# A change to a kernel

A Trainium2 kernel in Tile. Each change is traced through the code before it is run; then its result is given, and at the end why.

## The inputs

From the reference program:

~~~python
D_MODEL = 1024
BATCH = 1
SEQ = 128
DEPTH = 1
DEC_BATCH = 1
DEC_SEQ = 1024
PAST_LEN = 128
GRID_W = 64
N_FOURIER_GROUPS = 4
FOURIER_GROUP = D_MODEL // 8
D_FOURIER = N_FOURIER_GROUPS * FOURIER_GROUP
N_HEADS = 8
QK_NOPE = D_MODEL // 16
QK_ROPE = D_MODEL // 32
V_DIM = D_MODEL // 16
Q_RANK = D_MODEL // 4
KV_RANK = D_MODEL // 8
D_ATTN = N_HEADS * V_DIM
ROPE_THETA = 10000.0
EPS = 1e-6
Q_BLOCK = 128
SPLITS = (D_FOURIER, D_FOURIER, Q_RANK, KV_RANK, QK_ROPE, D_ATTN, D_MODEL, D_MODEL)
D_IN = 2 * D_FOURIER + Q_RANK + KV_RANK + QK_ROPE + D_ATTN + 2 * D_MODEL
kernel_name = 'fnet_mla_gated_hybrid_dit_step'
_drawn_inputs = setup_inputs
def setup_inputs(seed: int = 0) -> dict:
    key = jax.random.key(seed)
    ks = jax.random.split(key, 20)
    f32 = jnp.float32
    def nrm(k, shape, scale=1.0):
        return jax.random.normal(k, shape, dtype=f32) * scale
    return {
        'x_prompt': nrm(ks[0], (BATCH, SEQ, D_MODEL)),
        'x_sample': nrm(ks[1], (DEC_BATCH, DEC_SEQ, D_MODEL)),
        'cache_ckv': nrm(ks[2], (DEC_BATCH, DEPTH, PAST_LEN, KV_RANK)),
        'cache_krope': nrm(ks[3], (DEC_BATCH, DEPTH, PAST_LEN, QK_ROPE)),
        'c': nrm(ks[4], (DEC_BATCH, D_MODEL)),
        'c_ctx': nrm(ks[5], (D_MODEL,)),
        'w_ada': nrm(ks[6], (DEPTH, D_MODEL, 3 * D_MODEL), 0.5 * D_MODEL ** -0.5),
        'b_ada': nrm(ks[7], (DEPTH, 3 * D_MODEL), 0.02),
        'w_in': nrm(ks[8], (DEPTH, D_MODEL, D_IN), D_MODEL ** -0.5),
        'q_norm_g': 1.0 + nrm(ks[9], (DEPTH, Q_RANK), 0.02),
        'w_uq': nrm(ks[10], (DEPTH, Q_RANK, N_HEADS * (QK_NOPE + QK_ROPE)), Q_RANK ** -0.5),
        'kv_norm_g': 1.0 + nrm(ks[11], (DEPTH, KV_RANK), 0.02),
        'w_ukv': nrm(ks[12], (DEPTH, KV_RANK, N_HEADS * (QK_NOPE + V_DIM)), KV_RANK ** -0.5),
        'w_f_out': nrm(ks[13], (DEPTH, D_FOURIER, D_MODEL), D_FOURIER ** -0.5),
        'w_a_out': nrm(ks[14], (DEPTH, D_ATTN, D_MODEL), D_ATTN ** -0.5),
        'w_out': nrm(ks[15], (DEPTH, D_MODEL, D_MODEL), D_MODEL ** -0.5),
        'final_norm_g': 1.0 + nrm(ks[16], (D_MODEL,), 0.02),
    }
def setup_inputs(seed=0):
    import zlib
    import numpy as np
    out = dict(_drawn_inputs(seed))
    spreads = {}
    factors = {'cache_ckv': 8.0,
     'cache_krope': 8.0,
     'q_norm_g': 8.0,
     'w_uq': 3.951,
     'final_norm_g': 2.857}
    for name, (base, spread) in spreads.items():
        noise = np.random.default_rng([zlib.crc32(name.encode()), seed]).standard_normal(out[name].shape)
        drawn = base * np.exp(spread * noise) if base else spread * noise
        out[name] = __import__('jax').numpy.asarray(drawn.astype(out[name].dtype))
    for name, factor in factors.items():
        out[name] = (out[name] * factor).astype(out[name].dtype)
    return out
~~~

## The kernel

This version passes the check below.

~~~python
from contextlib import ExitStack
import numpy as np
import concourse.bass as bass
import concourse.tile as tile
from concourse import mybir
from concourse._compat import with_exitstack
F32 = mybir.dt.float32
F32R = mybir.dt.float32r
I32 = mybir.dt.int32
AF = mybir.ActivationFunctionType
ALU = mybir.AluOpType
AX = mybir.AxisListType
D = 1024
P = 128
KD = 8
NL = 1024
NT = 1152
CH = 384
NH = 8
EPS = 1e-6
NU = 39
NF = 3
@with_exitstack
def kernel_body(ctx: ExitStack, tc: tile.TileContext, a: dict):
    nc = tc.nc
    pe, act, dve, pool = nc.tensor, nc.scalar, nc.vector, nc.gpsimd
    cpool = ctx.enter_context(tc.tile_pool(name="cpool", bufs=1))
    upool = ctx.enter_context(tc.tile_pool(name="upool", bufs=NU))
    hpool = ctx.enter_context(tc.tile_pool(name="hpool", bufs=4))
    spool = ctx.enter_context(tc.tile_pool(name="spool", bufs=4))
    psum = ctx.enter_context(tc.tile_pool(name="psum", bufs=1, space=bass.MemoryType.PSUM))
    dram = ctx.enter_context(tc.tile_pool(name="dram", bufs=1, space=bass.MemoryType.DRAM))
    cnt = [0]
    def nm(s):
        cnt[0] += 1
        return f"{s}_{cnt[0]}"
    def U(shape, dt=F32, s="u"):
        return upool.tile(shape, dt, tag="u", name=nm(s))
    def H(shape, dt=F32, s="h"):
        return hpool.tile(shape, dt, tag="h", name=nm(s))
    def S(shape, dt=F32, tag="s1k", bufs=4, s="s"):
        return spool.tile(shape, dt, tag=tag, bufs=bufs, name=nm(s))
    def C(shape, dt=F32, s="c"):
        n = nm(s)
        return cpool.tile(shape, dt, tag=n, name=n)
    def MM():
        return psum.tile([P, 512], F32, tag="mm", bufs=8, name=nm("mm"))
    def hi_pool(out, x):
        pool.tensor_scalar(out=out, in0=x, scalar1=1.0, scalar2=1.0, op0=ALU.mult, op1=ALU.mult)
    def lo_dve(out, x, hi):
        dve.tensor_tensor(out=out, in0=x, in1=hi.bitcast(F32), op=ALU.subtract)
    def mm3(out, lh, ll, rh, rl, start, stop, after=False):
        i = pe.matmul(out, lh, rh, start=start, stop=False)
        if after:
            tc.keep_in_program_order(i)
        pe.matmul(out, lh, rl, start=False, stop=False)
        pe.matmul(out, ll, rh, start=False, stop=stop)
    def rsqrt(out, ms, n):
        av = S([P, n], tag="rs", bufs=10)
        dve.tensor_scalar(out=av, in0=ms, scalar1=EPS, scalar2=None, op0=ALU.add)
        g = S([P, n], I32, tag="rs", bufs=10)
        dve.tensor_scalar(out=g, in0=av.bitcast(I32), scalar1=1, scalar2=None, op0=ALU.logical_shift_right)
        g2 = S([P, n], I32, tag="rs", bufs=10)
        dve.tensor_scalar(out=g2, in0=g, scalar1=-1.0, scalar2=float(0x5F3759DF), op0=ALU.mult, op1=ALU.add)
        y = g2.bitcast(F32)
        for i in range(4):
            t = S([P, n], tag="rs", bufs=10)
            dve.tensor_tensor(out=t, in0=y, in1=av, op=ALU.mult)
            t2 = S([P, n], tag="rs", bufs=10)
            dve.scalar_tensor_tensor(out=t2, in0=t, scalar=-0.5, in1=y, op0=ALU.mult, op1=ALU.mult)
            yn = out if i == 3 else S([P, n], tag="rs", bufs=10)
            dve.scalar_tensor_tensor(out=yn, in0=t2, scalar=1.5, in1=y, op0=ALU.add, op1=ALU.mult)
            y = yn
    ident = C([P, P])
    nc.sync.dma_start(ident, a["ident"])
    hot = C([P, 2])
    nc.sync.dma_start(hot, a["hot"])
    early = U([P, 274], s="early")
    nc.sync.dma_start(early, a["early"])
    cT = early[:, 0:256]
    bcol = early[:, 256:272]
    sel = early[:, 272:274]
    wut = []
    for g in range(4):
        w = U([P, D], s="wut")
        nc.sync.dma_start(w, a["w_uT"][g])
        wut.append(w)
    CS = U([P, 6, P], F32R, "cs")
    pool.dma_start(CS, a["chan"])
    def load_x(t):
        x = U([P, D], s="x")
        src = a["x_sample"][t * P : (t + 1) * P, :] if t < 8 else a["x_prompt"]
        nc.sync.dma_start(x, src)
        return x
    xt = [load_x(t) for t in range(9)]
    sg = U([P, 256], s="sg")
    act.activation(sg, cT, AF.Sigmoid)
    cs = C([P, 8, 32])
    dve.tensor_tensor(out=cs.rearrange("p a b -> p (a b)"), in0=cT, in1=sg, op=ALU.mult)
    dve.tensor_scalar(out=bcol[:, 8:16], in0=bcol[:, 8:16], scalar1=1.0, scalar2=None, op0=ALU.add)
    def ada_rows(parts, kper, n):
        ps = MM()
        for k in range(8):
            g = k % 4
            pe.matmul(
                ps[32 * g : 32 * g + 32, 0:n],
                cs[:, k, :],
                parts[k // kper][:, k % kper, :],
                start=(k < 4),
                stop=(k >= 4),
                tile_position=(0, 32 * g),
            )
        ada = U([P, n], s="ada")
        act.copy(ada, ps[:, 0:n])
        return ada
    WPh, WPl = [], []
    wuh, wul = [], []
    for g in range(4):
        h, l = U([P, D], F32R, "wuh"), U([P, D], F32R, "wul")
        hi_pool(h, wut[g])
        lo_dve(l, wut[g], h)
        wuh.append(h)
        wul.append(l)
    def perm(dst, src, op):
        sv = src.rearrange("p (g c) -> p g c", c=P)
        op(dst[:, 0:256].rearrange("p (g c) -> p g c", c=64), sv[:, :, 0:64])
        op(dst[:, 256:260].rearrange("p (g c) -> p g c", c=1), sv[:, :, 64:65])
        op(dst[:, 260:512].rearrange("p (g c) -> p g c", c=63), sv[:, :, 65:128])
    def wprime(k):
        if k % 2 == 0:
            WPh.append(U([P, 2, 512], F32R, "wph"))
            WPl.append(U([P, 2, 512], F32R, "wpl"))
        ps = MM()
        for g in range(4):
            sl = slice(k * P, (k + 1) * P)
            mm3(ps[:, g * P : (g + 1) * P], wuh[g][:, sl], wul[g][:, sl], CS[:, 0, :], CS[:, 1, :], True, True)
        f = U([P, 512], F32, "wpf")
        perm(f, ps, act.copy)
        h = WPh[k // 2][:, k % 2, :]
        hi_pool(h, f)
        lo_dve(WPl[k // 2][:, k % 2, :], f, h)
    xT = [U([P, NT], F32, "xT") for _ in range(8)]
    ms_x = C([P, 9])
    rs_x = C([P, 9])
    for c in range(3):
        for j in range(3):
            t = 3 * c + j
            junk = S([P, D], mybir.dt.bfloat16, tag="junk", bufs=1)
            act.activation(junk, xt[t], AF.Square, scale=1.0 / 32.0, accum_out=ms_x[:, t : t + 1])
        for k in (range(3 * c, 3 * c + 3) if c < 2 else range(6, 8)):
            wprime(k)
        rsqrt(rs_x[:, 3 * c : 3 * c + 3], ms_x[:, 3 * c : 3 * c + 3], 3)
        for j in range(3):
            t = 3 * c + j
            dve.tensor_scalar(out=xt[t], in0=xt[t], scalar1=rs_x[:, t : t + 1], scalar2=None, op0=ALU.mult)
        for k in range(8):
            ps = MM()
            for j in range(3):
                pe.transpose(ps[:, j * P : (j + 1) * P], xt[3 * c + j][:, k * P : (k + 1) * P], ident)
            if k % 2:
                dve.tensor_copy(xT[k][:, c * CH : (c + 1) * CH], ps[:, :CH])
            else:
                act.copy(xT[k][:, c * CH : (c + 1) * CH], ps[:, :CH])
    xt = None
    shift = C([P, 8, 2])
    scale1 = C([P, 8, 2])
    xv = C([P, 8, 3])
    hTh, hTl = [], []
    acc = [MM() for _ in range(4)]
    accc = MM()
    for f in range(8):
        parts = []
        for q in range(2):
            w = U([P, 4, 256], s="wada")
            nc.sync.dma_start(w, a["w_ada"][f, q])
            parts.append(w)
        ada = ada_rows(parts, 4, 256)
        pt = MM()
        for b in range(2):
            pe.matmul(pt[:, 2 * b : 2 * b + 2], ada[:, b * P : (b + 1) * P], sel, start=True, stop=True)
        dve.tensor_tensor(out=shift[:, f, :], in0=pt[:, 0:2], in1=bcol[:, f : f + 1].to_broadcast([P, 2]), op=ALU.add)
        dve.tensor_tensor(out=scale1[:, f, :], in0=pt[:, 2:4], in1=bcol[:, 8 + f : 9 + f].to_broadcast([P, 2]), op=ALU.add)
        hf = xT[f]
        for lo, hi, m in ((0, NL, 0), (NL, NT, 1)):
            dve.tensor_scalar(
                out=hf[:, lo:hi], in0=hf[:, lo:hi],
                scalar1=scale1[:, f, m : m + 1], scalar2=shift[:, f, m : m + 1],
                op0=ALU.mult, op1=ALU.add,
            )
        fo = U([P, 2, 512], F32, "fo")
        pool.tensor_tensor(out=fo[:, 0, 1:512], in0=hf[:, 1:512], in1=hf[:, 1023:512:-1], op=ALU.add)
        pool.tensor_tensor(out=fo[:, 1, 1:512], in0=hf[:, 1:512], in1=hf[:, 1023:512:-1], op=ALU.subtract)
        dve.tensor_copy(fo[:, 0, 0:1], hf[:, 0:1])
        dve.memset(fo[:, 1, 0:1], 0.0)
        foh, fol = U([P, 2, 512], F32R, "foh"), U([P, 2, 512], F32R, "fol")
        act.copy(foh, fo)
        lo_dve(fol, fo, foh)
        hh, hl = U([P, NT], F32R, "hTh"), U([P, NT], F32R, "hTl")
        act.copy(hh, hf)
        lo_dve(hl, hf, hh)
        hTh.append(hh)
        hTl.append(hl)
        act.copy(xv[:, f, 0:1], hf[:, 512:513])
        hv = hf[:, 0:NL].rearrange("p (n two) -> p n two", two=2)
        junk = S([P, 512], mybir.dt.bfloat16, tag="junk", bufs=1)
        for e in range(2):
            act.activation(junk, hv[:, :, e], AF.Copy, accum_out=xv[:, f, 1 + e : 2 + e])
        wh, wl = WPh[f // 2][:, f % 2, :], WPl[f // 2][:, f % 2, :]
        for nt in range(4):
            sl = slice(nt * P, (nt + 1) * P)
            for e, cols in ((0, slice(0, 260)), (1, slice(260, 512))):
                mm3(acc[nt][:, cols], foh[:, e, sl], fol[:, e, sl], wh[:, cols], wl[:, cols],
                    f == 0 and e == 0, f == 7 and e == 1, after=(f == 0))
        mm3(accc, hh[:, NL:NT], hl[:, NL:NT], wh, wl, f == 0, f == 7)
    hxh, hxl = U([P, 8, P], F32R, "hxh"), U([P, 8, P], F32R, "hxl")
    xw = C([P, 8, 2])
    dve.tensor_copy(xw[:, :, 0:1], xv[:, :, 0:1])
    dve.tensor_tensor(out=xw[:, :, 1:2], in0=xv[:, :, 1:2], in1=xv[:, :, 2:3], op=ALU.subtract)
    xz = U([P, 8, P], F32, "xz")
    pool.memset(xz, 0.0)
    dve.tensor_copy(xz[:, :, 0:96:32], xw[:, :, 0:1].to_broadcast([P, 8, 3]))
    dve.tensor_copy(xz[:, :, 96:97], xw[:, :, 1:2])
    hi_pool(hxh, xz)
    lo_dve(hxl, xz, hxh)
    accx = MM()
    for k in range(8):
        mm3(accx[:, 0:260], hxh[:, k, :], hxl[:, k, :], WPh[k // 2][:, k % 2, 0:260], WPl[k // 2][:, k % 2, 0:260], k == 0, k == 7)
    def split_w(src, shape):
        raw = U(shape, F32, "wr")
        nc.sync.dma_start(raw, src)
        wh = U(shape, F32R, "wh")
        hi_pool(wh, raw)
        wl = U(shape, F32R, "wl")
        lo_dve(wl, raw, wh)
        return wh, wl
    def load_in(i):
        return split_w(a["w_in"][i], [P, 8, P])
    def proj(w, c):
        wh, wl = w
        ps = MM()
        sl = slice(c * CH, (c + 1) * CH)
        for k in range(8):
            mm3(ps[:, :CH], wh[:, k, :], wl[:, k, :], hTh[k][:, sl], hTl[k][:, sl], k == 0, k == 7)
        return ps
    def gated(w, out):
        for c in range(3):
            ps = proj(w, c)
            s = H([P, CH], s="sz")
            act.activation(s, ps[:, :CH], AF.Sigmoid)
            dve.tensor_tensor(out=out[:, c * CH : (c + 1) * CH], in0=ps[:, :CH], in1=s, op=ALU.mult)
    def load_r(src, shape):
        t = U(shape, F32R, "dft")
        pool.dma_start(t, src)
        return t
    wn = load_in(0)
    PQ = []
    C64 = U([P, 2, 5, 97], F32R, "c64")
    zer = U([P, 2, 5, 97], F32, "zer")
    pool.memset(zer, 0.0)
    hi_pool(C64, zer)
    for i in range(5):
        t = U([P, 2, 512], F32R, "pq")
        tq = t[:, :, 256:512].rearrange("p e (g c) -> p e g c", c=64)
        hi_pool(tq[:, :, :, 0], zer[:, 0, 0:2, 0:4])
        if i < 4:
            src = acc[i]
        else:
            src = U([P, 512], F32, "pqc")
            act.activation(src, accc, AF.Copy, scale=1.0 / 128.0)
        sq = src[:, 260:512].rearrange("p (g c) -> p g c", c=63)
        act.copy(t[:, 0, 0:256], src[:, 0:256])
        act.copy(tq[:, 0, :, 1:64], sq)
        act.copy(C64[:, 0, i, 0:97:32], src[:, 256:260])
        lo_dve(t[:, 1, 0:256], src[:, 0:256], t[:, 0, 0:256])
        lo_dve(tq[:, 1, :, 1:64], sq, tq[:, 0, :, 1:64])
        lo_dve(C64[:, 1, i, 0:97:32], src[:, 256:260], C64[:, 0, i, 0:97:32])
        PQ.append(t)
    ALT = U([P, 512], F32R, "alt")
    pool.dma_start(ALT, a["alt"])
    Xm = U([P, 353], F32R, "xm")
    Xf = U([P, 353], F32, "xf")
    pool.memset(Xf, 0.0)
    act.copy(Xf[:, 0:256], accx[:, 0:256])
    act.copy(Xf[:, 256:353:32], accx[:, 256:260])
    hi_pool(Xm, Xf)
    lo_dve(Xm[32:64, :], Xf[32:64, :], Xm[32:64, :])
    zf = []
    for m in range(4):
        w = wn
        wn = load_in((1, 2, 3, 16)[m])
        z = U([P, NT], F32, "zf")
        gated(w, z)
        zf.append(z)
    pcol = MM()
    pe.matmul(pcol[:, 0:2], Xf[:, 0:128], hot, start=True, stop=True)
    pe.matmul(pcol[:, 2:4], Xf[:, 128:256], hot, start=True, stop=True)
    pe.matmul(pcol[0:97, 4:6], Xf[:, 256:353], hot, start=True, stop=True)
    col = C([P, 6])
    dve.tensor_copy(col[:, 0:4], pcol[:, 0:4])
    dve.tensor_copy(col[0:97, 4:6], pcol[0:97, 4:6])
    pas, pbs, p64 = [MM(), MM()], [MM(), MM()], MM()
    for q in range(2):
        ch, cl, sh, sl_ = [load_r(a["pos"][m, q], [P, 2, 512]) for m in range(4)]
        for i in range(2):
            nt = 2 * q + i
            first, last = nt == 0, nt == 3
            for p in range(2):
                qs = slice(p * P, (p + 1) * P)
                mm3(pas[p], PQ[nt][:, 0, qs], PQ[nt][:, 1, qs], ch[:, i, :], cl[:, i, :], first, False)
            mm3(p64[0:97, :], C64[:, 0, nt, :], C64[:, 1, nt, :], ch[:, i, :], cl[:, i, :], first, False)
            for p in range(2):
                qs = slice(256 + p * P, 256 + (p + 1) * P)
                mm3(pbs[p], PQ[nt][:, 0, qs], PQ[nt][:, 1, qs], sh[:, i, :], sl_[:, i, :], first, last)
    for p in range(2):
        pe.matmul(pas[p], Xm[0:96, p * P : (p + 1) * P], ALT[0:96, :], start=False, stop=True)
    pe.matmul(p64[0:97, :], Xm[0:96, 256:353], ALT[0:96, :], start=False, stop=True)
    p64c = MM()
    mm3(p64c[0:97, 0:128], C64[:, 0, 4, :], C64[:, 1, 4, :], CS[:, 2, :], CS[:, 3, :], True, True)
    a64 = U([P, 640], F32, "a64")
    act.copy(a64[0:97, 0:512], p64[0:97, :])
    act.copy(a64[0:97, 512:640], p64c[0:97, 0:128])
    fz = []
    for p in range(2):
        qs = slice(p * P, (p + 1) * P)
        ss = slice(256 + p * P, 256 + (p + 1) * P)
        pa, pb, pc = pas[p], pbs[p], MM()
        mm3(pc[:, 0:128], PQ[4][:, 0, qs], PQ[4][:, 1, qs], CS[:, 2, :], CS[:, 3, :], True, True)
        mm3(pc[:, 128:256], PQ[4][:, 0, ss], PQ[4][:, 1, ss], CS[:, 4, :], CS[:, 5, :], True, True)
        A = U([P, 640], F32, "A")
        act.copy(A[:, 0:512], pa)
        act.copy(A[:, 512:640], pc[:, 0:128])
        Ev, Fv = U([P, 640], F32, "E"), U([P, 640], F32, "F")
        dve.tensor_tensor(out=Ev[:, 0:512], in0=A[:, 0:512], in1=pb, op=ALU.subtract)
        dve.tensor_tensor(out=Fv[:, 0:512], in0=A[:, 0:512], in1=pb, op=ALU.add)
        dve.tensor_tensor(out=Ev[:, 512:640], in0=A[:, 512:640], in1=pc[:, 128:256], op=ALU.subtract)
        dve.tensor_tensor(out=Fv[:, 512:640], in0=A[:, 512:640], in1=pc[:, 128:256], op=ALU.add)
        for r in range(2):
            f = U([P, NT], F32, "f")
            z = zf[2 * p + r]
            if r == 0:
                x0, x1 = Ev, Fv
            else:
                x0, x1 = Fv, Ev
                for i in range(2):
                    g = 2 * p + i
                    act.copy(Fv[64 * i : 64 * i + 1, :], a64[32 * g : 32 * g + 1, :])
                    act.copy(Ev[64 * i : 64 * i + 1, 0:512], a64[32 * g : 32 * g + 1, 0:512])
                    act.copy(col[64 * i : 64 * i + 1, 2 * p : 2 * p + 1], col[32 * g : 32 * g + 1, 4:5])
            pool.tensor_tensor(out=f[:, 0:512], in0=x0[:, 0:512], in1=z[:, 0:512], op=ALU.mult)
            dve.tensor_tensor(out=f[:, 1023:512:-1], in0=x1[:, 1:512], in1=z[:, 1023:512:-1], op=ALU.mult)
            dve.tensor_tensor(out=f[:, 512:513], in0=col[:, 2 * p : 2 * p + 1], in1=z[:, 512:513], op=ALU.mult)
            dve.tensor_tensor(out=f[:, NL:NT], in0=x0[:, 512:640], in1=z[:, NL:NT], op=ALU.mult)
            fh, fl = U([P, NT], F32R, "fh"), U([P, NT], F32R, "fl")
            hi_pool(fh, f)
            lo_dve(fl, f, fh)
            fz.append((fh, fl))
    mf_d = dram.tile([8, P, NT], F32, name="mf_d")
    ga_d = dram.tile([8, P, NT], F32, name="ga_d")
    def load_half(name, m):
        return split_w(a[name][m], [P, 4, P])
    def merge_gate(w, m):
        gt = U([P, NT], F32, "ga")
        for c in range(3):
            pg = proj(w, c)
            act.activation(gt[:, c * CH : (c + 1) * CH], pg[:, :CH], AF.Sigmoid)
        nc.sync.dma_start(ga_d[m], gt)
    for m in range(NF):
        w = wn
        wn = load_in(17 + m if m < NF - 1 else 8)
        merge_gate(w, m)
    wg, wf = wn, load_half("w_f_out", 0)
    for m in range(8):
        mf = U([P, NT], F32, "mf")
        nxt = None
        for c in range(3):
            sl = slice(c * CH, (c + 1) * CH)
            pg = proj(wg, c)
            s = H([P, CH], s="sgf")
            act.activation(s, pg[:, :CH], AF.Sigmoid)
            ps = MM()
            for k in range(4):
                mm3(ps[:, :CH], wf[0][:, k, :], wf[1][:, k, :], fz[k][0][:, sl], fz[k][1][:, sl], k == 0, k == 3)
            dve.tensor_tensor(out=mf[:, sl], in0=ps[:, :CH], in1=s, op=ALU.mult)
            if c == 0:
                nxt = (load_in(9 + m if m < 7 else 16 + NF), load_half("w_f_out", m + 1) if m < 7 else None)
        wg, wf = nxt
        nc.sync.dma_start(mf_d[m], mf)
    fz = None
    wn = wg
    w4h, w4l = [], []
    for q in range(4):
        h, l = split_w(a["w416"][q], [P, 2, 416])
        w4h.append(h)
        w4l.append(l)
    mid = U([P, 896], s="mid")
    nc.sync.dma_start(mid[:, 0:512], a["mid"])
    nc.sync.dma_start(mid[:, 512:768], a["q_norm_g"].to_broadcast([P, 256]))
    nc.sync.dma_start(mid[:, 768:896], a["kv_norm_g"].to_broadcast([P, 128]))
    rck = mid[:, 0:256].rearrange("p (t i) -> p t i", i=32)
    rsk = mid[:, 256:512].rearrange("p (t i) -> p t i", i=32)
    gq, gkv = mid[:, 512:768], mid[:, 768:896]
    cqh = [U([P, NT], F32R, "cqh") for _ in range(2)]
    cql = [U([P, NT], F32R, "cql") for _ in range(2)]
    kvh, kvl = U([P, NT], F32R, "kvh"), U([P, NT], F32R, "kvl")
    kch, kcl = C([P, P], F32R, "kch"), C([P, P], F32R, "kcl")
    KB = [(U([P, NT], F32R, "kh"), U([P, NT], F32R, "kl")) for _ in range(2)]
    KC = [(C([P, P], F32R, "kch"), C([P, P], F32R, "kcl")) for _ in range(2)]
    def put_kv(ckvn, krd, kv_h, kv_l, kb, sl):
        pt = MM()
        pe.transpose(pt[:, 0:128], ckvn, ident)
        pe.transpose(pt[0:64, 128:256], krd, ident)
        act.copy(kv_h, pt[:, 0:128])
        lo_dve(kv_l, pt[:, 0:128], kv_h)
        for h, l in kb:
            act.copy(h[64:128, sl], pt[0:64, 128:256])
            dve.tensor_tensor(out=l[64:128, sl], in0=pt[0:64, 128:256], in1=h[64:128, sl].bitcast(F32), op=ALU.subtract)
    cc_t = S([P, P], tag="s512", bufs=4)
    nc.sync.dma_start(cc_t, a["cache_ckv"])
    ck_t = S([P, 64], tag="s256", bufs=4)
    nc.sync.dma_start(ck_t[:, 0:32], a["cache_krope"])
    nc.sync.dma_start(ck_t[:, 32:64], a["cache_krope"])
    put_kv(cc_t, ck_t, kvh[:, 1024:1152], kvl[:, 1024:1152], KB, slice(1024, 1152))
    def low_mm(c):
        pss = []
        ms = S([P, 3, 2], tag="ms", bufs=4)
        for j in range(3):
            t = 3 * c + j
            ps = MM()
            sl = slice(t * P, (t + 1) * P)
            for k in range(8):
                mm3(ps[:, 0:416], hTh[k][:, sl], hTl[k][:, sl], w4h[k // 2][:, k % 2, :], w4l[k // 2][:, k % 2, :], k == 0, k == 7)
            junk = S([P, 256], F32, tag="s1k")
            act.activation(junk, ps[:, 0:256], AF.Square, scale=1.0 / 16.0, accum_out=ms[:, j, 0:1])
            act.activation(junk[:, 0:128], ps[:, 256:384], AF.Square, scale=float(128.0 ** -0.5), accum_out=ms[:, j, 1:2])
            pss.append(ps)
        rs = S([P, 6], tag="ms", bufs=4)
        rsqrt(rs, ms.rearrange("p a b -> p (a b)"), 6)
        res = []
        for j in range(3):
            t = 3 * c + j
            ps = pss[j]
            cqn = S([P, 256], tag="s1k")
            dve.scalar_tensor_tensor(out=cqn, in0=ps[:, 0:256], scalar=rs[:, 2 * j : 2 * j + 1], in1=gq, op0=ALU.mult, op1=ALU.mult)
            ckn = S([P, P], tag="s512", bufs=4)
            dve.scalar_tensor_tensor(out=ckn, in0=ps[:, 256:384], scalar=rs[:, 2 * j + 1 : 2 * j + 2], in1=gkv, op0=ALU.mult, op1=ALU.mult)
            kd = S([P, 64], tag="s256", bufs=4)
            if t < 8:
                t1 = S([P, 2, 2, 8], tag="s128", bufs=4)
                xk = ps[:, 384:416].rearrange("p (a b i) -> p a b i", a=2, b=2)
                sn = rsk[:, t, :].rearrange("p (a b i) -> p a b i", a=2, b=2)
                for b in range(2):
                    dve.tensor_tensor(out=t1[:, :, b, :], in0=xk[:, :, 1 - b, :], in1=sn[:, :, b, :], op=ALU.mult)
                t2 = S([P, 32], tag="s128", bufs=4)
                dve.tensor_tensor(out=t2, in0=ps[:, 384:416], in1=rck[:, t, :], op=ALU.mult)
                for b in range(2):
                    dve.tensor_tensor(out=kd[:, 32 * b : 32 * b + 32], in0=t2, in1=t1.rearrange("p a b i -> p (a b i)"), op=ALU.add)
            else:
                for b in range(2):
                    act.copy(kd[:, 32 * b : 32 * b + 32], ps[:, 384:416])
                nc.sync.dma_start(a["state_ckv"], ckn)
                nc.sync.dma_start(a["state_krope"], kd[:, 0:32])
            res.append((cqn, ckn, kd))
        return res
    def low_tr(c, res):
        for j in range(3):
            t = 3 * c + j
            sl = slice(t * P, (t + 1) * P)
            cqn, ckn, kd = res[j]
            if t < 8:
                put_kv(ckn, kd, kvh[:, sl], kvl[:, sl], KB, sl)
            else:
                put_kv(ckn, kd, kch, kcl, KC, slice(0, 128))
            pt = MM()
            for k in range(2):
                pe.transpose(pt[:, k * P : (k + 1) * P], cqn[:, k * P : (k + 1) * P], ident)
            for k in range(2):
                act.copy(cqh[k][:, sl], pt[:, k * P : (k + 1) * P])
                lo_dve(cql[k][:, sl], pt[:, k * P : (k + 1) * P], cqh[k][:, sl])
    for i, m in enumerate(range(NF, 8)):
        w = wn
        wn = load_in(17 + m if m < 7 else 4)
        if i < 3:
            low = low_mm(i)
        merge_gate(w, m)
        if i < 3:
            low_tr(i, low)
    za = []
    for m in range(4):
        w = wn
        if m < 3:
            wn = load_in(5 + m)
        z = U([P, NT], F32, "za")
        gated(w, z)
        za.append(z)
    hTh = hTl = None
    wvh, wvl = split_w(a["w_uv"], [P, 512])
    V = []
    for kt in range(10):
        lh = kvh[:, kt * P : (kt + 1) * P] if kt < 9 else kch
        ll = kvl[:, kt * P : (kt + 1) * P] if kt < 9 else kcl
        ps = MM()
        mm3(ps, lh, ll, wvh, wvl, True, True)
        v = U([P, 8, P], F32R, "v")
        pv = ps.rearrange("p (h d) -> p h d", d=64)
        act.copy(v[:, :, 0:64], pv)
        lo_dve(v[:, :, 64:128], pv, v[:, :, 0:64])
        V.append(v)
    TAB = U([P, NT], F32, "tab")
    nc.sync.dma_start(TAB, a["tab"])
    SSP = [C([P, 2, 9, 3]) for _ in range(2)]
    for t in SSP:
        dve.memset(t, 0.0)
    def split_s(src, shape):
        raw = S(shape, F32, tag="s1k")
        nc.sync.dma_start(raw, src)
        wh = S(shape, F32R, tag="w1k", bufs=8)
        hi_pool(wh, raw)
        wl = S(shape, F32R, tag="w1k", bufs=8)
        lo_dve(wl, raw, wh)
        return wh, wl
    def head_weights(h):
        return split_s(a["w_uk"][h], [P, 64]), split_s(a["w_uq"][h], [P, 2, P])
    def k_chunk(h, wk, c):
        e = h % 2
        ps = MM()
        if c < 3:
            sl = slice(c * CH, (c + 1) * CH)
            n = CH
            rh, rl, kh, kl = kvh[:, sl], kvl[:, sl], KB[e][0][0:64, sl], KB[e][1][0:64, sl]
        else:
            n = P
            rh, rl, kh, kl = kch, kcl, KC[e][0][0:64, :], KC[e][1][0:64, :]
        mm3(ps[0:64, 0:n], wk[0], wk[1], rh, rl, True, True)
        act.copy(kh, ps[0:64, 0:n])
        lo_dve(kl, ps[0:64, 0:n], kh)
    def q_chunk(wq, c):
        sl = slice(c * CH, (c + 1) * CH)
        ps = MM()
        for k in range(2):
            mm3(ps[:, :CH], wq[0][:, k, :], wq[1][:, k, :], cqh[k][:, sl], cql[k][:, sl], k == 0, k == 1)
        qf = H([P, CH], s="qf")
        dve.tensor_tensor(out=qf, in0=ps[:, :CH], in1=TAB[:, sl], op=ALU.mult)
        q = U([P, 2, CH], F32R, "q")
        hi_pool(q[:, 0, :], qf)
        lo_dve(q[:, 1, :], qf, q[:, 0, :])
        return q
    def scores(h, c, j, q):
        e = h % 2
        t = 3 * c + j
        qs = slice(j * P, (j + 1) * P)
        nb = S([P, 1], tag="nb", bufs=4)
        if t == 8:
            ps = MM()
            mm3(ps[:, 0:128], q[:, 0, qs], q[:, 1, qs], KC[e][0], KC[e][1], True, True)
            dve.tensor_reduce(out=nb, in_=ps[:, 0:128], axis=AX.X, op=ALU.min)
            return [ps], nb
        pss = []
        mx = S([P, 3], tag="mx", bufs=4)
        for kc in range(3):
            ps = MM()
            sl = slice(kc * CH, (kc + 1) * CH)
            mm3(ps[:, :CH], q[:, 0, qs], q[:, 1, qs], KB[e][0][:, sl], KB[e][1][:, sl], True, True)
            dve.tensor_reduce(out=mx[:, kc : kc + 1], in_=ps[:, :CH], axis=AX.X, op=ALU.min)
            pss.append(ps)
        dve.tensor_reduce(out=nb, in_=mx, axis=AX.X, op=ALU.min)
        return pss, nb
    def exps(h, t, pss, nb):
        e = h % 2
        SS = SSP[(h // 2) % 2]
        if t == 8:
            p = S([P, P], tag="pc", bufs=2)
            act.activation(p, pss[0][:, 0:128], AF.Exp, scale=-1.0, bias=nb, accum_out=SS[:, e, 8, 0:1])
            return p
        p = U([P, NT], F32, "p")
        for kc in range(3):
            act.activation(p[:, kc * CH : (kc + 1) * CH], pss[kc][:, :CH], AF.Exp, scale=-1.0, bias=nb,
                           accum_out=SS[:, e, t, kc : kc + 1])
        return p
    class Group:
        def __init__(self, h, c, pr, osb):
            self.h, self.c, self.pr, self.osb = h, c, pr, osb
            self.nq = 3 if c < 2 else 2
            self.n = self.nq * P
            self.po = None
            self.ts = {}
        def trans(self, k3):
            n = self.n
            th = U([P, 3, CH], F32R, "th")
            tl = U([P, 3, CH], F32R, "tl")
            for i in range(3):
                kt = 3 * k3 + i
                pt = MM()
                for j in range(self.nq):
                    pe.transpose(pt[:, j * P : (j + 1) * P], self.pr[j][:, kt * P : (kt + 1) * P], ident)
                act.copy(th[:, i, 0:n], pt[:, 0:n])
                lo_dve(tl[:, i, 0:n], pt[:, 0:n], th[:, i, 0:n])
            self.ts[k3] = (th, tl)
            if k3 == 2 and self.c == 2:
                pt = MM()
                pe.transpose(pt[:, 0:P], self.pr[2], ident)
                th = S([P, P], F32R, tag="s512", bufs=4)
                tl = S([P, P], F32R, tag="s512", bufs=4)
                act.copy(th, pt[:, 0:P])
                lo_dve(tl, pt[:, 0:P], th)
                self.ts[3] = (th, tl)
        def values(self, k3):
            h, n = self.h, self.n
            if self.po is None:
                self.po = MM()
            po = self.po
            th, tl = self.ts.pop(k3)
            for i in range(3):
                kt = 3 * k3 + i
                pe.matmul(po[:, 0:n], V[kt][:, h, :], th[:, i, 0:n], start=(kt == 0), stop=False)
                pe.matmul(po[:, 0:n], V[kt][:, h, :], tl[:, i, 0:n], start=False, stop=(kt == 8))
            if k3 == 2:
                if self.c == 2:
                    th, tl = self.ts.pop(3)
                    pe.matmul(po[:, n:CH], V[9][:, h, :], th, start=True, stop=False)
                    pe.matmul(po[:, n:CH], V[9][:, h, :], tl, start=False, stop=True)
                e = h % 2
                ob = H([64, CH], s="ob")
                act.copy(ob, po[64:128, :CH])
                dve.tensor_tensor(out=self.osb[64 * e : 64 * e + 64, self.c * CH : (self.c + 1) * CH],
                                  in0=po[0:64, :CH], in1=ob, op=ALU.add)
    def finish_pair(p, osb):
        ssum = S([P, 18], tag="ms", bufs=4)
        dve.tensor_reduce(out=ssum, in_=SSP[p % 2].rearrange("p a b c -> p (a b) c"), axis=AX.X, op=ALU.add)
        rsm = S([P, 2, 9], tag="rsm", bufs=2)
        dve.reciprocal(rsm.rearrange("p a b -> p (a b)"), ssum)
        for c in range(3):
            sl = slice(c * CH, (c + 1) * CH)
            ps = MM()
            for j in range(3):
                t = 3 * c + j
                rb = S([P, 2, 64], tag="s512", bufs=4)
                dve.tensor_copy(rb, rsm[:, :, t : t + 1].to_broadcast([P, 2, 64]))
                pe.transpose(ps[:, j * P : (j + 1) * P], rb.rearrange("p a b -> p (a b)"), ident)
            dve.tensor_tensor(out=za[p][:, sl], in0=ps[:, :CH], in1=za[p][:, sl], op=ALU.mult)
            pool.tensor_tensor(out=za[p][:, sl], in0=osb[:, sl], in1=za[p][:, sl], op=ALU.mult)
    wk, wq = head_weights(0)
    for c in range(4):
        k_chunk(0, wk, c)
    qn = q_chunk(wq, 0)
    prev = None
    late = []
    osb = None
    def step_rest(k3):
        todo = list(late)
        late.clear()
        if prev is not None:
            prev.trans(k3)
            late.append((prev, k3))
        return todo
    def run_values(todo):
        for g, k3 in todo:
            g.values(k3)
            if k3 == 2 and g.c == 2 and g.h % 2 == 1:
                finish_pair(g.h // 2, g.osb)
    for h in range(NH):
        if h % 2 == 0:
            osb = U([P, NT], F32, "osb")
        for c in range(3):
            q = qn
            pr = []
            for j in range(3):
                t = 3 * c + j
                pss, nb = scores(h, c, j, q)
                todo = step_rest(j)
                pr.append(exps(h, t, pss, nb))
                run_values(todo)
                if c == 0 and j == 0 and h + 1 < NH:
                    wkn, wqn = head_weights(h + 1)
                if h + 1 < NH and t in (3, 4, 6, 7):
                    k_chunk(h + 1, wkn, {3: 0, 4: 1, 6: 2, 7: 3}[t])
                if j == 1:
                    if c < 2:
                        qn = q_chunk(wq, c + 1)
                    elif h + 1 < NH:
                        wq = wqn
                        qn = q_chunk(wq, 0)
            prev = Group(h, c, pr, osb)
    for k3 in range(3):
        run_values(step_rest(k3))
    run_values(late)
    ath, atl = [], []
    for p in range(4):
        h = U([P, NT], F32R, "ath")
        l = U([P, NT], F32R, "atl")
        hi_pool(h, za[p])
        lo_dve(l, za[p], h)
        ath.append(h)
        atl.append(l)
    mh, ml = [], []
    wn = load_half("w_a_out", 0)
    for m in range(8):
        w = wn
        if m < 7:
            wn = load_half("w_a_out", m + 1)
        ga = U([P, NT], F32, "gal")
        nc.sync.dma_start(ga, ga_d[m])
        mf = U([P, NT], F32, "mfl")
        nc.sync.dma_start(mf, mf_d[m])
        h = U([P, NT], F32R, "mh")
        l = U([P, NT], F32R, "ml")
        for c in range(3):
            sl = slice(c * CH, (c + 1) * CH)
            ps = MM()
            for k in range(4):
                mm3(ps[:, :CH], w[0][:, k, :], w[1][:, k, :], ath[k][:, sl], atl[k][:, sl], k == 0, k == 3)
            dve.tensor_tensor(out=ga[:, sl], in0=ps[:, :CH], in1=ga[:, sl], op=ALU.mult)
            pool.tensor_tensor(out=mf[:, sl], in0=mf[:, sl], in1=ga[:, sl], op=ALU.add)
            act.copy(h[:, sl], mf[:, sl])
            lo_dve(l[:, sl], mf[:, sl], h[:, sl])
        mh.append(h)
        ml.append(l)
    selb = U([P, 2, P], F32, "selb")
    nc.sync.dma_start(selb, a["selb"])
    gate = [U([P, D], F32, "gate") for _ in range(2)]
    bg = U([P, D], F32, "bg")
    nc.sync.dma_start(bg, a["b_gate"].to_broadcast([P, D]))
    for j in range(2):
        parts = []
        for q in range(4):
            w = U([P, 2, 512], s="wgate")
            nc.sync.dma_start(w, a["w_gate"][j, q])
            parts.append(w)
        ada = ada_rows(parts, 2, 512)
        for m in range(2):
            ps = MM()
            pe.matmul(ps, selb[:, m, :], ada, start=True, stop=True)
            sl = slice(j * 512, (j + 1) * 512)
            dve.tensor_tensor(out=gate[m][:, sl], in0=ps, in1=bg[:, sl], op=ALU.add)
    fg = U([P, D], F32, "fg")
    nc.sync.dma_start(fg, a["final_norm_g"].to_broadcast([P, D]))
    wo = {}
    for hf in range(2):
        for q in range(4):
            wo[hf, q] = split_w(a["w_out"][hf, q], [P, 2, 512])
    for t in range(9):
        x = load_x(t)
        g = gate[0 if t < 8 else 1]
        sl = slice(t * P, (t + 1) * P)
        for hf in range(2):
            ps = MM()
            for k in range(8):
                wh, wl = wo[hf, k // 2]
                mm3(ps, mh[k][:, sl], ml[k][:, sl], wh[:, k % 2, :], wl[:, k % 2, :], k == 0, k == 7)
            fs = slice(hf * 512, (hf + 1) * 512)
            tg = U([P, 512], F32, "tg")
            dve.tensor_tensor(out=tg, in0=ps, in1=g[:, fs], op=ALU.mult)
            pool.tensor_tensor(out=x[:, fs], in0=x[:, fs], in1=tg, op=ALU.add)
        y = U([P, D], F32, "y")
        ms = S([P, 1], tag="ms", bufs=4)
        act.activation(y, x, AF.Square, scale=1.0 / 32.0, accum_out=ms)
        rs = S([P, 1], tag="ms", bufs=4)
        rsqrt(rs, ms, 1)
        dve.scalar_tensor_tensor(out=y, in0=x, scalar=rs, in1=fg, op0=ALU.mult, op1=ALU.mult)
        dst = a["y_sample"][t * P : (t + 1) * P, :] if t < 8 else a["y_prompt"]
        nc.sync.dma_start(dst, y)
def _round12(v):
    b = np.ascontiguousarray(v, np.float32).view(np.uint32).astype(np.uint64)
    b = (b + 0x7FF + ((b >> 12) & 1)) & 0xFFFFF000
    return b.astype(np.uint32).view(np.float32)
def _hilo(v):
    h = _round12(v.astype(np.float32))
    return h, _round12((v - h.astype(np.float64)).astype(np.float32))
def _constants():
    k = {}
    k["ident"] = np.eye(P, dtype=np.float32)
    selb = np.zeros((P, 2, P), np.float32)
    for p in range(P):
        if p % 32 < 2:
            selb[p, p % 32, :] = 1.0
    k["selb"] = selb
    hot = np.zeros((P, 2), np.float32)
    hot[96, 0] = 1.0 / np.sqrt(float(NL * P))
    k["hot"] = hot
    i = np.arange(P)
    ang = 2 * np.pi * ((i[:, None] * i[None, :]) % P) / P
    cc, sc = np.cos(ang), np.sin(ang)
    mats = []
    for m in (np.concatenate([cc[:, 0:65], sc[:, 1:64]], 1), cc, sc):
        mats += list(_hilo(m))
    k["chan"] = np.ascontiguousarray(np.stack(mats, 1))
    s = 1.0 / np.sqrt(float(NL * P))
    n = np.arange(512)
    ah, al = _hilo(s * (1.0 - 2.0 * (n % 2)))
    alt = np.zeros((P, 512), np.float32)
    alt[0], alt[32], alt[64] = ah, ah, al
    k["alt"] = alt
    ang = 2 * np.pi * ((n[:, None] * n[None, :]) % NL) / NL
    mats = []
    for m in (np.cos(ang) * s, np.sin(ang) * s):
        mats += list(_hilo(m))
    k["pos"] = np.ascontiguousarray(
        np.stack([m.reshape(2, 2, P, 512).transpose(0, 2, 1, 3) for m in mats])
    )
    t = np.arange(NL)
    inv = 10000.0 ** (-np.arange(0, 16, 2) / 16.0)
    ar, ac = (t // 64)[:, None] * inv, (t % 64)[:, None] * inv
    ang = np.concatenate([ar, ar, ac, ac], 1)
    sign = np.tile(np.concatenate([-np.ones(8), np.ones(8)]), 2)
    cos, sin = np.cos(ang), np.sin(ang) * sign
    k["mid"] = np.ascontiguousarray(
        np.concatenate([v.reshape(8, P, 32).transpose(1, 0, 2).reshape(P, 256) for v in (cos, sin)], 1).astype(np.float32)
    )
    tab = np.ones((P, NT))
    tab[64:96, :NL], tab[96:128, :NL] = cos.T, sin.T
    tab[96:128, NL:] = 0.0
    k["tab"] = (tab * -(96.0 ** -0.5)).astype(np.float32)
    return k
_OUTS = [
    ("y_prompt", (P, D), (1, P, D)),
    ("y_sample", (NL, D), (1, NL, D)),
    ("state_ckv", (P, P), (1, 1, P, P)),
    ("state_krope", (P, 32), (1, 1, P, 32)),
]
def _layout(inp):
    c = np.ascontiguousarray
    r = {k: np.asarray(v) for k, v in inp.items()}
    o = {}
    o["x_sample"], o["x_prompt"] = c(r["x_sample"][0]), c(r["x_prompt"][0])
    early = np.zeros((P, 274), r["c"].dtype)
    ct = early[:, 0:256].reshape(P, 8, 32)
    ct[:, :, 0] = r["c"][0].reshape(8, P).T
    ct[:, :, 1] = r["c_ctx"].reshape(8, P).T
    early[:, 0:256] = ct.reshape(P, 256)
    b = r["b_ada"][0]
    early[:, 256:272] = b[:2048].reshape(16, P).T
    for p in range(P):
        if p % 32 < 2:
            early[p, 272 + p % 32] = 1.0
    o["early"] = early
    o["b_gate"] = c(b[2048:].reshape(1, D))
    wa = r["w_ada"][0]
    ss = np.stack([wa[:, :1024].reshape(D, 8, P), wa[:, 1024:2048].reshape(D, 8, P)], 2).reshape(2, 4, P, 8, 256)
    o["w_ada"] = c(ss.transpose(3, 0, 2, 1, 4))
    o["w_gate"] = c(wa[:, 2048:].reshape(4, 2, P, 2, 512).transpose(3, 0, 2, 1, 4))
    w = r["w_in"][0]
    o["w_uT"] = c(w[:, 0:512].T.reshape(4, P, D))
    lower = np.arange(64)
    upper = np.concatenate([[64], 128 - np.arange(1, 64)])
    order = np.concatenate([g * P + half for p in range(2) for half in (lower, upper) for g in (2 * p, 2 * p + 1)])
    big = np.concatenate([w[:, 512:1024][:, order], w[:, 1440:4000]], 1)
    o["w_in"] = c(big.reshape(8, P, 24, P).transpose(2, 1, 0, 3))
    o["w416"] = c(w[:, 1024:1440].reshape(4, 2, P, 416).transpose(0, 2, 1, 3))
    o["q_norm_g"], o["kv_norm_g"] = c(r["q_norm_g"].reshape(1, 256)), c(r["kv_norm_g"].reshape(1, P))
    o["cache_ckv"], o["cache_krope"] = c(r["cache_ckv"][0, 0]), c(r["cache_krope"][0, 0])
    wq = r["w_uq"][0].reshape(2, P, NH, 96)
    swap = np.arange(32).reshape(2, 2, 8)[:, ::-1, :].reshape(32)
    ext = np.concatenate([wq, wq[..., 64:][..., swap]], -1)
    o["w_uq"] = c(ext.transpose(2, 1, 0, 3))
    wkv = r["w_ukv"][0].reshape(P, NH, P)
    o["w_uk"] = c(wkv[:, :, :64].transpose(1, 0, 2))
    o["w_uv"] = c(wkv[:, :, 64:].reshape(P, 512))
    for n, v in (("w_f_out", r["w_f_out"][0][order]), ("w_a_out", r["w_a_out"][0])):
        o[n] = c(v.reshape(4, P, 8, P).transpose(2, 1, 0, 3))
    o["w_out"] = c(r["w_out"][0].reshape(4, 2, P, 2, 512).transpose(3, 0, 2, 1, 4))
    o["final_norm_g"] = c(r["final_norm_g"].reshape(1, D))
    return o
def kernel(**inputs):
    import concourse.bacc as _bacc
    import concourse.tile as _tile
    from concourse.bass_utils import run_bass_kernel_spmd as _run
    nc = _bacc.Bacc("TRN2", target_bir_lowering=False, num_devices=1)
    arrays, args = {}, {}
    for name, v in {**_layout(inputs), **_constants()}.items():
        arrays[f"in_{name}"] = v
        args[name] = nc.dram_tensor(f"in_{name}", v.shape, mybir.dt.from_np(v.dtype), kind="ExternalInput").ap()
    for name, shape, _ in _OUTS:
        args[name] = nc.dram_tensor(f"out_{name}", shape, F32, kind="ExternalOutput").ap()
    with _tile.TileContext(nc) as tc:
        kernel_body(tc, args)
    r = _run(nc, [arrays], core_ids=[0])
    return tuple(np.asarray(r.results[0][f"out_{n}"]).reshape(s) for n, _, s in _OUTS)
~~~

## The check

Each version is built for the chip and then run in the instruction-level simulator with its race detector on. The run must end, and the outputs must be finite and agree with the reference within bounds. A version can fail by a data race, a semaphore race, a deadlock, NaN or inf, wrong values, a read of memory that it has not written, or a refusal by the build. The simulator fills memory that was never written with NaN and refuses most reads of bytes that still belong to an earlier tile. Tile gives a tile its slot at its first write; tiles of one tag take their slots in the order in which the code first writes them, while other ready work may be reordered; a deadlock over slots is found when the kernel is built.

## Change 1, to the kernel above

~~~diff
--- before.py
+++ after.py
@@ -870,7 +870,7 @@
         args[name] = nc.dram_tensor(f"in_{name}", v.shape, mybir.dt.from_np(v.dtype), kind="ExternalInput").ap()
     for name, shape, _ in _OUTS:
         args[name] = nc.dram_tensor(f"out_{name}", shape, F32, kind="ExternalOutput").ap()
-    with _tile.TileContext(nc) as tc:
+    with _tile.TileContext(nc, linearize=True) as tc:
         kernel_body(tc, args)
     r = _run(nc, [arrays], core_ids=[0])
     return tuple(np.asarray(r.results[0][f"out_{n}"]).reshape(s) for n, _, s in _OUTS)
~~~

### Trace

1. One hunk, in `kernel()`: `_tile.TileContext(nc)` becomes `_tile.TileContext(nc, linearize=True)`. No tile, shape, tag, index or instruction changes. By its name the option makes the traced instructions one line in code order. Its implementation is not printed. What it touches is the order in which first writes and last reads meet the slot pools: `u` (39 slots), `mm` (8 PSUM banks) and the small tags.

2. Can a single order create a race or wrong data? Every former dependency points from earlier code to later code, so code order satisfies each of them. The values computed do not change: `start`/`stop` groups such as `acc[nt]` stay in their written order, and `keep_in_program_order` asks for the same thing. Races and wrong values close here.

3. The open question is slots. A tile takes its slot at its first write and frees it after its last accessor. In strict code order, later work cannot be pulled forward to free one. So count live `u` tiles at each first write.
Opening: `early` 1, `wut` 4, `CS` 1, `xt` 9, `sg` 1 = 16. After the splits: early, CS, xt 9, wuh/wul 8 = 19. Chunk c=0: WP 4, plus the first 7 `xT` at the transposes = 30. c=1: three xt gone, the eighth `xT` +1, WP +2, f +1 = 31. End: early, CS, WP 8, xT 8 = 18.

4. f loop, f=0: 18 + parts 2 + ada 1 = 21. Last trip f=7: early, CS, WP 8, xT 1, hT 14 = 25; fo, foh, fol, hh, hl bring 30. PSUM: acc 4 + accc 1 + two temporaries = 7 of 8. Both fit.

5. Fourier part. Base CS 1 + hT 16 + wn 2 + C64 1 + PQ 5 + ALT, Xm, Xf 3 = 28. At m=3: zf 3, raw/wh/wl 3 = 34. The `pos` loads come after Xf is freed: 31 + 4 = 35. The p=0, r=1 trip, with E, F, f, fh, fl live, reaches 35. PSUM holds pas 2, pbs 2, p64 1 and one more. Fits.

6. Fourier output loop: hT 16, wg 2, fz 8, wf 2, mf 1 = 29. At c==0 `load_in` leaves 31, and `load_half` peaks at 34. Fits.

7. Low-rank section. After `fz` is finished: hT 16 + wn 2 = 18. w4h/w4l add 8 = 26, `mid` 27. The cache `put_kv` writes kvh, kvl and the four KB tiles: 33.
Trip i=0: `wn = load_in(...)` takes raw, wh, wl = 36, then 35 once raw is done. `merge_gate(w, m)` writes gt = 36; w and gt then end, 33. `low_tr(0, low)` first writes cqh 2 and cql 2: 37.

8. Trip i=1 begins with `w = wn; wn = load_in(17 + m ...)`. Live: hT 16, w 2, w4 8, mid 1, kv 2, KB 4, cq 4 = 37. `raw` takes slot 38, `wh` slot 39. Then `lo_dve(wl, raw, wh)` needs a 40th slot while reading raw and wh, so neither of those can be freed first.

9. Can any of the 37 end earlier in code order? hTh/hTl are read by `low_mm(1)` and `merge_gate` afterwards; w by this trip's `merge_gate`, after the load; w4 and mid by `low_mm(1)` and `low_mm(2)`; kv, KB and cq by later chunks and the heads. All last accesses lie behind the `wl` write. None frees.

10. How does the passing order escape this? The `merge_gate` matmuls need only w, hT and PSUM. The low_mm results take 3 banks and the gate's three `proj` results take 3 more, 6 of 8. Those matmuls can run before `wl` is written, although gt waits, and then w frees two slots. This hoisting is exactly what a forced code order forbids: the `wl` write waits for a release behind the proj matmuls, and these are chained behind the `wl` write.

11. Weighing: values and races are unaffected. The fault met first is the 40th `u` tile at i=1 in a pool of 39, a cycle over slots that the build finds. The remaining doubt is whether the option orders instructions before slot allocation or only chains an order already chosen; the printed lines do not settle it, and the Trainium skill does not say. The forecast is a deadlock at build.

Verdict before the run: it deadlocks (chance of passing: 20 in 100).

### Result

The version deadlocked.

~~~text
DeadlockException: Deadlock detected!
Tile wl_562_3409 (needed by I-3410, InstTensorTensor from kernel.py::51) is waiting for a slot of tag 'u' of pool 'upool' (bufs=39); all of that tag's slots are held by cqh_491_3090, cqh_492_3091, cql_493_3092, cql_494_3093, hTh_153_570, hTh_164_636, hTh_175_702, hTh_186_768, hTh_197_834, hTh_208_900, hTh_219_966, hTh_230_1032, hTl_154_571, hTl_165_637, hTl_176_703, hTl_187_769, hTl_198_835, hTl_209_901, hTl_220_967, hTl_231_1033, kh_499_3098, kh_501_3100, kl_500_3099, kl_502_3101, kvh_495_3094, kvl_496_3095, mid_490_3086, wh_479_3064, wh_482_3070, wh_485_3076, wh_488_3082, wh_511_3122, wh_561 [cut]
If the tiles on a line above must be live at the same time, raise bufs= for their tag or give some of them another tag.
  line 873, in kernel: with _tile.TileContext(nc, linearize=True) as tc:
~~~

## Trying a fix

Step 8 found this fault: wl_562_3409, the `lo_dve` result of the `load_in` of trip i=1, is the 40th tile for bufs=39. The holders' list is cut. Writing the next weights after `merge_gate`, once w and gt end, supplies the slot in code order.

~~~diff
--- before.py
+++ after.py
@@ -479,8 +479,8 @@
     for i, m in enumerate(range(NF, 8)):
         w = wn
-        wn = load_in(17 + m if m < 7 else 4)
         if i < 3:
             low = low_mm(i)
         merge_gate(w, m)
+        wn = load_in(17 + m if m < 7 else 4)
         if i < 3:
             low_tr(i, low)
~~~

Trip i=1 now holds 37, reaches 38 with gt, drops to 35 and returns to 38 while splitting; trip 2 needs no more. Counts for later code: heads peak at 37, final projection at 37, and PSUM stays under 8 banks. Space and values do not change. The remaining risk is a miscounted later slot or an unseen effect of `linearize=True`. Chance of passing: 88 in 100.

The patched version passed the check.

The pass bears out the forced order of this prefetch as the fault, and the patch cures it, keeping `linearize=True` and `NU = 39`. It moves the prefetch behind `merge_gate`; speed was not timed. The forecast's "heads peak at 37" is one too high: at j=2 `pss, nb = scores(h, c, j, q)` reads `q` for the last time before `trans` writes its pair, so the peak is 36. A simulator pass settles nothing about the chip.

## Why change 1 failed

The deciding rule comes from the code and the message: tag `u` has `NU = 39` slots, and a slot returns only after its tile's last accessor. In one forced line those accessors stand behind the blocked `lo_dve(wl, raw, wh)`. The same lines stand in the passing kernel, where the scheduler may likely run the gate's matmuls early and free the old pair; that order is not printed.

On a chip. The build stops while the instructions are being ordered, so no program exists and nothing reaches a chip.

The trace in hindsight. Steps 8 and 9 decided it and hold; their count agrees with the message as far as it is printed.

Step 4's "bring 30" is too high. At f=7 `early` has its last reads in the `pt` matmuls and the `scale1` line, before `fo`, and `fo` ends once `fol` is written, so `hh` and `hl` bring 28. Its "parts 2 + ada 1 = 21" is also too high in code order: the matmuls read `parts` for the last time before `ada` is first written, giving 20 at the loads and 19 at `ada`. Its "two temporaries = 7 of 8" should be 6, since `ps` ends before `pt` is written.

Step 5's "reaches 35" for p=0, r=1 is too high: `CS`, hT 16, wn 2, `PQ[4]`, `a64`, three zf, E, F, the first fh/fl and f make 29. The earlier 35 at the `pos` loads is right.

Step 10 rests on unseen scheduler behaviour; no run shows the freeing order. The deadlock settles step 11's doubt: the option does bind the order while slots are given. The patched version agrees with this, since moving one load within that order lets the build finish.

To carry over. When a change forces the scheduler into code order, recount the live tiles of each tag at every first write in that order, especially where a prefetch splits new weights before the old ones are last read.
